# A change to a kernel

A Trainium2 kernel in raw Bass. Each change is traced through the code before it is run; then its result is given, and at the end why.

## The inputs

From the reference program:

~~~python
D_MODEL = 1024
BATCH = 1
SEQ = 512
DEPTH = 1
HEAD_DIM = 64
Q_BLOCK = 128
A_HEADS = 4
A_PATTERNS = ((128, 1), (512, 4), (2048, 16))
A_GROUPS = 3
A_WIDTH = A_HEADS * HEAD_DIM
B_HEADS = 4
B_WIDTH = B_HEADS * HEAD_DIM
IDX_HEADS = 4
IDX_DIM = 64
TOPK_MAX = 256
C_HEADS = 4
C_WIDTH = C_HEADS * HEAD_DIM
C_LORA_W = 32
C_LORA_A = 32
C_LORA_G = 64
C_LORA_V = 16
C_IN = 3 * C_WIDTH + C_LORA_W + C_LORA_A + C_LORA_G
C_GN_EPS = 64e-5
D_HEADS = 4
D_INNER = D_HEADS * HEAD_DIM
D_GROUPS = 2
D_STATE = 64
D_CONV = 4
D_CHUNK = 128
D_XBC = D_INNER + 2 * D_GROUPS * D_STATE
D_NORM_EPS = 1e-5
N_BRANCH = 4
BRANCH_WIDTH = 256
N_EXPERT_GROUPS = 4
EXPERTS_PER_GROUP = 8
N_EXPERTS = N_EXPERT_GROUPS * EXPERTS_PER_GROUP
TOP_K_EXPERTS = 2
D_EXPERT = 512
MOE_BLOCK = 128
LN_EPS = 1e-5
DEEPNORM_ALPHA = (2 * DEPTH) ** 0.25
DEEPNORM_BETA = (8 * DEPTH) ** -0.25
IN_WIDTH = sum(size for _, size in IN_SEGMENTS)
_first_inputs = first_inputs
_narrow_inputs = first_inputs
def setup_inputs(seed=0):
    out = dict(first_inputs(seed))
    for name, value in second_inputs(seed + 1).items():
        if name != "x":
            out[name + "_2"] = value
    return out
def setup_inputs(seed=0):
    import zlib
    import numpy as np
    out = dict(_drawn_inputs(seed))
    spreads = {}
    factors = {'ctx_2': 8.0,
     'c_ctx_2': 5.579,
     'b_ada_2': 8.0,
     'g_attn_2': 8.0,
     'w_in_2': 3.884,
     'g_qa_2': 8.0,
     'w_uq_2': 8.0,
     'g_kva_2': 8.0,
     'w_ukv_2': 6.491,
     'g_mla_q_2': 8.0,
     'g_mla_k_2': 8.0,
     'g_na_q_2': 8.0,
     'g_na_k_2': 8.0,
     'rpb_2': 8.0,
     'w_mla_o_2': 6.539,
     'w_na_o_2': 4.628,
     'w_out_2': 3.965,
     'g_mlp_2': 6.758}
    for name, (base, spread) in spreads.items():
        noise = np.random.default_rng([zlib.crc32(name.encode()), seed]).standard_normal(out[name].shape)
        drawn = base * np.exp(spread * noise) if base else spread * noise
        out[name] = jnp.asarray(drawn.astype(out[name].dtype))
    for name, factor in factors.items():
        out[name] = (out[name] * factor).astype(out[name].dtype)
    return out
~~~

## The kernel

This version passes the check below. Parts that the changes do not touch are left out, as marked.

~~~python
from contextlib import ExitStack
import concourse.bass as bass
from concourse import mybir
F32 = mybir.dt.float32
I32 = mybir.dt.int32
U32 = mybir.dt.uint32
ALU = mybir.AluOpType
ACT = mybir.ActivationFunctionType
AX = mybir.AxisListType.X
P = 128
BANK = 512
BANKS = 8
T = 512
TT = T // P
# ... lines 15 to 20 left out
TILE = DK * BANK
# ... lines 22 to 40 left out
LN_EPS = 1e-5
ALPHA = 2.0 ** 0.25
# ... lines 43 to 48 stand in the diff
class Route:
    def __init__(self, dest, gate, expert, order):
        self.dest, self.gate, self.expert, self.order = dest, gate, expert, order
class Group:
    def __init__(self, pe, evac, on, tile=None, after=(), needs=(), other=None, pool="", reads=(), dma=False, into=None):
        self.dma, self.awaited, self.into, self.bank = dma, None, into, None
        self.pe, self.evac, self.on, self.tile, self.other = pe, evac, on, tile, other
        self.after, self.needs, self.pool, self.reads = tuple(after), tuple(needs), pool, tuple(reads)
class Entry:
    def __init__(self, head, parts, n, turns, masks=None):
        self.head, self.parts, self.n, self.turns, self.masks = head, parts, n, turns, masks
class Quad:
    def __init__(self, steps, weigh, out, width):
        self.steps, self.weigh, self.out, self.width = steps, weigh, out, width
def on_scalar(eng):
    return isinstance(eng, bass.BassScalarEngine)
class Signals:
    def __init__(self, nc, stage):
        self._nc, self._stage, self._made = nc, stage, {}
    def __getitem__(self, name):
# ... lines 69 to 84 stand in the diff
        self.eng.wait_ge(self.sem, self.n)
    def post(self, ins):
        self.n += 1
        ins.then_inc(self.sem, 1)
class Stage:
    def __init__(self, nc, name):
        self.nc, self.name = nc, name
    def __enter__(self):
        self.ctx = ExitStack()
        self.sig = Signals(self.nc, self.name)
        return self
# ... lines 96 to 103 stand in the diff
        self.bufs = [ring[:, i, :] for i in range(RING)]
        self.tiles, self.groups_done = tiles, groups_done
        self.slot, self.prior, self.turn = [], [], []
        newest, uses = {}, {}
        for i, allowed in enumerate(slots):
            if i == held[1] + 1:
                newest[held[0]] = held[1]
            s = min(allowed, key=lambda x: newest.get(x, -1))
            self.slot.append(s)
            self.prior.append(newest.get(s))
            newest[s] = i
            uses[s] = uses.get(s, 0) + (tiles[i][3] if len(tiles[i]) > 3 else 1)
            self.turn.append(uses[s])
        self.landed = [nc.alloc_semaphore(name=f"weights_landed{s}") for s in range(1 + max(max(x) for x in slots))]
        self.issued, self.taken = 0, 0
        self.last_group = {}
# ... lines 120 to 122 left out
    def load(self, sp):
        while self.issued < len(self.tiles):
# ... lines 125 to 127 left out
            if self.prior[i] is not None and self.prior[i] not in self.last_group:
# ... lines 129 to 131 left out
            parts = src if isinstance(src, list) else [src]
            if self.prior[i] is not None:
                sp.wait_ge(self.groups_done, self.last_group[self.prior[i]])
            k = view.shape[1] // len(parts)
            for x, part in enumerate(parts):
                sp.dma_start(view[:, x * k:(x + 1) * k, :], part).then_inc(self.landed[self.slot[i]], 16)
            self.issued += 1
    def arrived(self, pe, i):
        pe.wait_ge(self.landed[self.slot[i]], 16 * self.turn[i])
# ... lines 141 to 144 left out
def group(pe, evac, on, tile=None, after=(), needs=(), other=None, pool="", reads=(), dma=False, into=None):
    return Group(pe, evac, on, tile, after, needs, other, pool, reads, dma, into)
# ... lines 147 to 157 left out
def products(M, name, groups, tiles=0, pools=ALL_BANKS, extra=None):
    nc, W = M.nc, M.weights
# ... lines 160 to 167 stand in the diff
            g.landed = g.awaited or sig[f"landed{sum(x.dma for x in groups[:groups.index(g)])}"]
            continue
        if g.into is None:
            tally[g.on] += 1
            g.count = tally[g.on]
        if g.pe:
# ... lines 174 to 176 left out
            if end.bank is None:
# ... lines 178 to 183 left out
            if g.tile is not None:
                W.last_group[g.tile] = base + g.number + 1
            if g.other is not None:
# ... lines 187 to 189 left out
    def wait_moves(eng, of):
        for on in "vsg":
            counts = [g.count for g in of if g.on == on and not g.dma]
            if counts:
                eng.wait_ge(moved[on], max(counts))
        for g in of:
            if g.dma:
                eng.wait_ge(g.landed, 16)
    def over(eng):
        for on in "vs":
            eng.wait_ge(moved[on], tally[on])
    with nc.Block() as block:
# ... lines 202 to 211 left out
        def _(pe):
            seen = -1
            for g in made:
                if g.tile is not None and g.tile > seen:
                    W.arrived(pe, g.tile)
                    seen = g.tile
                if g.other is not None:
                    W.arrived(pe, g.other)
                wait_moves(pe, g.needs)
                if g.before:
                    pe.wait_ge(moved[g.before.on], g.before.count)
                g.pe(pe, g.bank).then_inc(W.groups_done, 1)
# ... lines 224 to 230 stand in the diff
                wait_moves(eng, g.after)
                for r in g.reads:
                    eng.wait_ge(W.groups_done, base + r.number + 1)
                if g.dma:
                    g.evac(eng, None, link).then_inc(g.landed, 16)
                elif g.pe:
                    eng.wait_ge(W.groups_done, base + g.number + 1)
                    g.evac(eng, g.bank, link).then_inc(moved[on], 1)
                else:
                    g.evac(eng, None, link).then_inc(moved[on], 1)
# ... lines 241 to 246 stand in the diff
            if "vector" in then:
# ... lines 248 to 254 left out
        def _(pool):
            if extra and "gpsimd" in extra:
                extra["gpsimd"](pool)
            if any(g.on == "g" for g in groups):
# ... lines 259 to 265 stand in the diff
    if scale is None:
        return eng.tensor_copy(out, in_)
# ... lines 268 to 272 left out
def column_groups(M, tile, c0, width, xT, out, on="v", scale=None, rows=T, evac=None, needs=()):
# ... lines 274 to 278 left out
        def pe(pe_, bank, r0=r0, n=n):
            return matmuls(pe_, bank[0:width, 0:n],
                           [(w[:, j, c0:c0 + width], xT[:, j, r0:r0 + n]) for j in range(k)])
        def ev(eng, bank, link, r0=r0, n=n):
# ... lines 283 to 285 left out
        groups.append(group(pe, ev, on, tile, needs=needs))
    return groups
def four_columns(M, tile, c0, xT, parts, on="v"):
# ... lines 289 to 296 left out
def picked_rows(M, parts, dst, of, on="v"):
# ... lines 298 to 303 left out
def picked_columns(M, parts, dst, of, on="v"):
    return group(lambda pe, bank: pe.matmul(bank[0:4, :], M.pick[:, :], parts, start=True, stop=True),
                 lambda eng, bank, link: move(eng, dst, bank[0:4, :]), on, needs=(of,))
def row_groups(M, tile, c0, width, xT, outs, on="vs", rows=T, evac=None, needs=()):
# ... lines 308 to 311 left out
        def pe(pe_, bank, t=t):
            return matmuls(pe_, bank[:, 0:width],
                           [(xT[:, j, t * P:(t + 1) * P], w[:, j, c0:c0 + width]) for j in range(k)])
        def ev(eng, bank, link, t=t):
# ... lines 316 to 320 left out
def transposes(M, src, dst, rows, cols, on="vs", evac=None, needs=None):
# ... lines 322 to 336 left out
def attend(M, st, name, quads, heads, nk, chunks, bufs=None, pool="scores"):
    slots = 3
    S, PT = bufs or (st.sb(f"{name}_S", [P, slots, heads, nk]), st.sb(f"{name}_PT", [P, 2, 2, chunks, 2 * P]))
# ... lines 340 to 345 left out
    masked = steps[0][2][0].masks is not None
    scored, maxed, exped, normed, turned, weighed = {}, {}, {}, {}, {}, {}
    def score(i):
# ... lines 349 to 355 left out
        def mask(dve, bank, link):
# ... lines 357 to 361 left out
            dve.wait_ge(link.sem, link.n)
# ... lines 363 to 456 left out
    link = Chain(pool, st.sig["made"])
# ... lines 458 to 460 left out
        link(pool.affine_select(out=ap, in_=ap, compare_op=op, fill=fill_value, base=0, pattern=pattern,
                                channel_multiplier=1))
# ... lines 463 to 471 left out
    nc, link = M.nc, Chain(pool, sig["windows"])
    def keep(ap, pattern, base, cm, fill_value):
        link(pool.affine_select(out=ap, in_=ap, compare_op=ALU.is_ge, fill=fill_value, base=base,
                                pattern=pattern, channel_multiplier=cm))
# ... lines 476 to 495 left out
def load_x(M, st):
    sig, ada = st.sig, M.ada
    x_rows = M.mixed[:, :, :, :].rearrange("p i k n -> p (i k n)").rearrange("p (t d) -> p t d", t=TT)
    def sync(sp):
        sp.dma_start(x_rows[:, :, :], M.A["x"].rearrange("o (t p) d -> p (o t) d", p=P)
                     ).then_inc(sig["x_in"], 16)
# ... lines 502 to 504 left out
        link = Chain(pool, sig["pick"])
# ... lines 506 to 514 left out
    def first_pe(pe, bank):
        pe.wait_ge(sig["ident"], 1)
        pe.wait_ge(sig["x_in"], 16)
# ... lines 518 to 540 left out
        def ev(eng, bank, link, r0, n, g=g, x=x, dst=dst, scale=scale):
# ... lines 542 to 574 left out
def branch_a_scores(M, st, qT, kT, S, band, block, stats):
    top = st.sb("top", [P, A_G, TT, A_H])
    gs, done = [], []
    for pair in range(2):
        for g, tiles in ((0, (0, 1)), (0, (2, 3)), (1, range(TT)), (2, range(TT))):
# ... lines 580 to 591 left out
            def masked(dve, bank, link, g=g, tiles=tiles, blocks=blocks, c0=c0, heads=heads):
# ... lines 593 to 598 left out
                dve.wait_ge(link.sem, link.n)
# ... lines 600 to 618 left out
    work = st.sb("work", [P, TT, A_H])
# ... lines 620 to 673 left out
        def scale(dve, _, link, h=h):
# ... lines 675 to 698 left out
        def weigh(pe, bank, pair=pair):
# ... lines 700 to 716 left out
        weighed.append(group(weigh, lambda eng, bank, link, pair=pair: move(eng, oT[:, pair, :], bank), "v",
                             needs=turns[h - 1] + turns[h]))
# ... lines 719 to 764 left out
        def choose(dve, _, link, t=t, n=n):
# ... lines 766 to 774 left out
def branches_ab(M, oT_a, oT_b, big, c_in, c_extra):
    nc = M.nc
    with Stage(nc, "ab") as st:
# ... lines 778 to 783 left out
        S = big[:, 0:A_H * A_COLS].rearrange("p (h n) -> p h n", h=A_H)
        with Stage(nc, "a") as sa:
# ... lines 786 to 816 left out
            values = branch_a_values(M, v)
# ... lines 818 to 847 left out
        link = Chain(pool, st.sig["masks"])
# ... lines 849 to 876 left out
def gate_and_out(M, t0, n, xT, oT, merged, sg, tmp, used, halves, gate_fn=None):
# ... lines 878 to 953 left out
            work = st.sb("work", [P, 4096 + 2048 + 8192])
# ... lines 955 to 959 left out
def branch_c(M, st, oT, big, work, pc, level, corner, upper, upper_eq, eye, heads, pair, reset, cols, mu, lora,
             merged, gates, ssm):
    A, sig, W = M.A, st.sig, M.weights
    def part(a, k):
        return work[:, a:a + k * T].rearrange("p (k n) -> p k n", k=k)
    def squares(a):
# ... lines 966 to 998 left out
        def pe_corners(pe, bank, par=par):
# ... lines 1000 to 1006 left out
        outer.append(group(pe_corners, lambda eng, bank, link, par=par: eng.tensor_tensor(
            MT[:, par, :, :, :].rearrange("p t h n -> p (t h) n"), bank.rearrange("p (x n) -> p x n", n=CH),
            corner[:, :].unsqueeze(1).to_broadcast([P, 8, CH]), ALU.mult), "v", needs=ready, after=ready))
# ... lines 1010 to 1026 left out
    made = tuple(rows + outer)
# ... lines 1028 to 1042 left out
def rwkv_operands(M, pc, mu, mix, steps, cols, lora, heads, pair, reset, r_hat, a_hat, b_hat, k_hat, rk, decay, ends,
# ... lines 1044 to 1070 left out
        def pe_gates(pe, bank, i=i):
# ... lines 1072 to 1076 left out
        gated.append(group(pe_gates, lambda act, bank, link, i=i: act.activation(
            g_rows[:, 2 * i:2 * i + 2, :].rearrange("p t n -> p (t n)"), bank, ACT.Copy), "s", needs=(lows,)))
# ... lines 1079 to 1082 left out
    squared = group(None, keys, "v", after=tuple(mixed[2:4]))
# ... lines 1084 to 1119 left out
    def hats(dve, _, link):
# ... lines 1121 to 1126 left out
        dve.wait_ge(link.sem, link.n)
# ... lines 1128 to 1140 left out
    def product(q, left, right, ev, on, needs, after=()):
# ... lines 1142 to 1176 left out
def rwkv_scan(M, r_hat, a_hat, ends, b_rows, k_rows, v_rows, NT, RBT, RKT, inv_T, u0, u, state, faded, y, made,
# ... lines 1178 to 1180 left out
    def clear(dve, _, link):
        link.post(dve.memset(u[:, :, :], 0.0))
        link(dve.memset(state[:, :, :, :], 0.0))
        return dve.memset(faded[:, :, :], 0.0)
    cleared = group(None, clear, "v", after=inverted)
    steps, states, lasts = [[cleared]], (cleared,), []
    for c in range(NCH):
# ... lines 1188 to 1190 left out
        def pe_u0(pe, bank, t=t, pb=pb, now=now, mine=mine):
# ... lines 1192 to 1198 left out
        def pe_u(pe, bank, t=t, pb=pb):
# ... lines 1200 to 1205 left out
        def pe_y(pe, bank, t=t, pb=pb, now=now, mine=mine):
# ... lines 1207 to 1218 left out
        def fade(dve, _, link, par=par, c=c):
# ... lines 1220 to 1225 left out
            dve.wait_ge(link.sem, link.n)
            return last
        fades = group(None, fade, "v", after=states)
        def pe_state(pe, bank, t=t, pb=pb):
# ... lines 1230 to 1236 left out
        def advance(dve, bank, link, par=par, c=c):
# ... lines 1238 to 1244 left out
            dve.wait_ge(link.sem, link.n)
            return last
        moved = group(pe_state, advance, "v", needs=(second,), after=(fades,))
# ... lines 1248 to 1251 left out
def rwkv_output(M, sig, y, v_rows, g_rows, bonus, sq, s, gw, gb, eps, scanned):
# ... lines 1253 to 1269 left out
    roots = [group(None, lambda act, _, link, i=i: act.activation(
        s[:, 1, 8 * i:8 * i + 8], s[:, 1, 8 * i:8 * i + 8], ACT.Sqrt, bias=eps[:, :], scale=1.0 / HD), "s",
        after=(counted[i],)) for i in range(2)]
# ... lines 1273 to 1287 left out
class Ssm:
    def __init__(self, M, st, big, work):
        self.M, self.sig = M, st.sig
        self.pre = big[:, 0:4 * T].rearrange("p (c n) -> p c n", c=4)
        self.wts = big[:, 2048:6144].rearrange("p (h s n) -> p h s n", h=2, s=TT)
        self.L_all = big[:, 6144:8192].rearrange("p (h n) -> p h n", h=4)
        self.chain = big[0:4, 2048:2048 + 6 * T].rearrange("p (i n) -> p i n", i=6)
        z = 6144
        self.silu_z = work[:, z + 6144:z + 7168].rearrange("p (t n) -> p t n", t=TT)
        self.dt_parts = work[:, z + 7168:z + 7680]
        self.dt_raw = self.dt_parts[0:4, :]
        self.xbc = work[:, 0:2048].rearrange("p (c n) -> p c n", c=4)
        self.x_rows = work[:, 2048:3072].rearrange("p (t n) -> p t n", t=TT)
        self.xdt = work[:, 3072:4096].rearrange("p (t n) -> p t n", t=TT)
        self.y = work[:, z:z + 1024].rearrange("p (t n) -> p t n", t=TT)
        self.fade = work[:, z + 1024:z + 2048].rearrange("p (a n) -> p a n", a=2)
        self.sq = work[:, z + 2048:z + 3072].rearrange("p (x n) -> p x n", x=8)
        self.dtl = work[0:4, z + 3072:z + 4096].rearrange("p (a n) -> p a n", a=2)
        self.small = st.sb("small", [4, 2])
        self.cw = st.sb("cw", [P, 4, 4])
        self.cb = st.sb("cb", [P, 4])
        self.skip = st.sb("skip", [P, 4])
        self.nw = st.sb("nw", [P, 256])
        self.mask = st.sb("mask", [P, P])
        self.dtl_rows = st.sb("dtl_rows", [P, 2, TT, 4])
        self.s = st.sb("d_s", [P, 2, 8])
        self.eps = st.sb("d_eps", [P, 1])
# ... lines 1315 to 1322 left out
    def landed(self, sp):
        sp.wait_ge(self.sig["ssm_in"], 6 * 16)
    def constants(self, pool):
        link = Chain(pool, self.sig["ssm_masks"])
        link(pool.memset(self.mask[:, :], 1.0))
        link(pool.affine_select(out=self.mask[:, :], in_=self.mask[:, :], compare_op=ALU.is_ge, fill=0.0,
                                base=0, pattern=[[1, P]], channel_multiplier=-1))
        link(pool.memset(self.eps[:, :], 1e-5))
    def projections(self, t0, free):
        M = self.M
# ... lines 1333 to 1344 left out
    conv, made, spread_ = mamba_conv(M, ssm)
# ... lines 1346 to 1444 left out
        def weigh(dve, bank, link, h=h, s=s, i=i, n=n):
# ... lines 1446 to 1473 left out
def merge_groups(M, tile_of, xT, oT, merged, sg, tmp, tiles, needs=(), free=()):
# ... lines 1475 to 1501 left out
def merged_parts(M, t0, xT, oT, merged, S, made, R, p1, sg, tmp, begun=0):
# ... lines 1503 to 1535 left out
        S = four_sums(st.sb("rows", [P, TILE]))
        made = row_sums(row_quarters(xT), S)
# ... lines 1538 to 1540 left out
def half_transposes(M, src, dst, r, on="vs", needs=(), after=(), evac=None):
    gs = []
    for j in range(0, DK, 2):
        def pe(pe_, bank, j=j):
# ... lines 1545 to 1549 left out
        def ev(eng, bank, link, j=j):
# ... lines 1551 to 1560 left out
def row_sums(a, S, after=()):
# ... lines 1562 to 1572 left out
def seven(M, ta, tb, a, S, made, R, p1, out, done=None, after=None, free=()):
# ... lines 1574 to 1576 left out
    made = made or [()] * 4
    old = after or [()] * 2
    def product(x, left, right, ev, on, needs, after=(), alone=False):
# ... lines 1580 to 1582 left out
    def pair(left, right, ev, on, needs, after=lambda x: (), alone=False):
        return [product(x, left, right, lambda eng, bank, link, x=x: ev(eng, bank, link, x), on, needs, after(x), alone)
                for x in range(2)]
    def right(i, reads, after=()):
# ... lines 1587 to 1643 left out
        sig = st.sig
# ... lines 1645 to 1673 left out
class Context:
    def __init__(self, M, st):
        flat = M.mixed[:, :, :, :].rearrange("p i k n -> p (i k n)")
        self.low = flat[:, 0:TC * D].rearrange("p (t d) -> p t d", d=D)
        self.x = flat[:, TC * D:].rearrange("p (t d) -> p t d", d=D)
        self.q, self.ckv = self.low[:, :, 0:Q_LORA], self.low[:, :, Q_LORA:D]
        self.hT = M.ctx_hT
        self.k_r = st.sb("c_k_r", [P, TC, ROPE])
        self.nq = st.sb("c_nq", [P, TC, NA_W])
        self.g = st.sb("c_g", [P, DK])
        self.gain = st.sb("c_gain", [P, DK, 2])
        self.token = st.sb("token", [P, TT], I32)
        self.sig = st.sig
def keys_in(M, tile, hT, ckv, k_r, needs=()):
# ... lines 1688 to 1691 left out
def mixer_out(M, merged, route):
    nc, A, C = M.nc, M.A, M.context
    with Stage(nc, "wout") as st:
        sig = st.sig
# ... lines 1696 to 1698 left out
        S = four_sums(merged[:, :, :].rearrange("p t d -> p (t d)"))
# ... lines 1700 to 1702 left out
        M.early = t0 + 2
# ... lines 1704 to 1717 left out
        made = row_sums(a, S, tuple(top + rest))
        out, ends, _ = seven(M, t0, t0 + 1, a, S, made, R, [parts[:, x_, 4, :] for x_ in range(2)],
                             lambda x_, i, j: parts[:, x_, 2 * i + j, :], done)
# ... lines 1721 to 1735 left out
        roots = [group(None, lambda act, _, link, t=t: act.activation(
# ... lines 1737 to 1740 left out
        stores = [group(None, lambda act, _, link, t=t: act.dma_start(M.x1[t * P:(t + 1) * P, :], x[:, t, :]), "s",
# ... lines 1742 to 1748 left out
        squares = Squares([C.low[:, t, :] for t in range(TC)])
        work, scaled_ = rms_groups(M, st, "c_rms", C.x, TC, 1, D, load=lambda t: sig[f"c_x{t}"], share=squares)
# ... lines 1751 to 1762 left out
def router(M, st, route, t0, turned):
    A, C, sig = M.A, M.context, st.sig
# ... lines 1765 to 1793 left out
    def load(sp):
        sp.wait_ge(sig["clear"], 1)
# ... lines 1796 to 1818 left out
    def tokens(pool):
        link = Chain(pool, sig["made"])
        pool.memset(w[:, :, :], 0.0).then_inc(sig["clear"], 1)
# ... lines 1822 to 1833 left out
        link(pool.affine_select(out=strict[:, :], in_=strict[:, :], compare_op=ALU.is_gt, fill=0.0,
                                base=0, pattern=[[1, P]], channel_multiplier=-1))
# ... lines 1836 to 1944 left out
PAIRS, QUADS = 8, 4
HEAVY = 2 * PAIRS
BLOCKS = PAIRS + QUADS
# ... lines 1948 to 1951 left out
def experts(M, route):
    nc = M.nc
    slot_rows = M.y_slot.rearrange("(p n) d -> n p d", n=NBLK)
    M.ctx_rows = M.ctx_kept.enter_context(nc.sbuf_tensor("ctx_rows", [P, TC * D], F32, side="right"))
    M.ctx_gain = M.ctx_kept.enter_context(nc.sbuf_tensor("ctx_gain", [P, 3, DK, 2], F32, side="right"))
    with Stage(nc, "moe") as st:
        sig, W = st.sig, M.weights
# ... lines 1959 to 1975 left out
        last = max(j for j, g in enumerate(filler[-1]) if g.tile is not None) + 1
# ... lines 1977 to 1980 left out
        def two(pe, bank, left, tile, cols, chunks):
            wa, wb = W.view(tile), W.view(tile + 1)
            for k in range(chunks):
                ends = dict(start=k == 0, stop=k == chunks - 1)
# ... lines 1985 to 1997 left out
        def turn_x(n, half):
            def pe(pe_, bank):
                if half == 0:
                    pe_.wait_ge(sig[f"x_in{n % 2}"], 16 * (n // 2 + 1))
# ... lines 2002 to 2007 left out
        def store(act, n):
            act.dma_start(slot_rows[n], y[:, n % 2, :]).then_inc(sig[f"y_out{n % 2}"], 16)
        def silu(act, bank, n):
            if n:
                store(act, n - 1)
            return act.activation(sg[:, n % 2, :], bank, ACT.Silu)
        def out(eng, bank, n, half):
            if n >= 2:
                eng.wait_ge(sig[f"y_out{n % 2}"], 16 * (n // 2))
            return move(eng, y[:, n % 2, half * BANK:(half + 1) * BANK], bank)
        full, downs = slice(0, BANK), ()
        def product(n, what, left, cols, chunks, evac, on, needs, after):
            tile = index[what, n, 0]
            if PAIRS <= n < BLOCKS:
# ... lines 2022 to 2026 left out
            if n == BLOCKS:
# ... lines 2028 to 2033 left out
        for n in range(BLOCKS + 1):
# ... lines 2035 to 2040 left out
            if n < BLOCKS:
# ... lines 2042 to 2053 left out
            if PAIRS <= n < BLOCKS:
# ... lines 2055 to 2059 left out
            if n < BLOCKS:
                gs += turned[n + 1]
            gs += here[:len(here) // 2] + [flip] + here[len(here) // 2:]
            if PAIRS <= n < BLOCKS:
                gs += [part for f in range(2) for part in (down[0][f], down[1][f])] + slots[0]
                gs += [part for f in range(2, 4) for part in (down[0][f], down[1][f])]
            elif n < BLOCKS:
# ... lines 2067 to 2069 left out
        def gathers(pool):
# ... lines 2071 to 2073 left out
            for n in range(BLOCKS + 1):
                if n >= 2:
                    pool.wait_ge(W.groups_done, base + turned[n - 2][1].number + 1)
                pool.indirect_dma_start(out=xg[:, n % 2, :], out_offset=None, in_=M.x1,
# ... lines 2078 to 2083 stand in the diff
        gs.insert(gs.index(downs[1]) + 1, group(None, store_last, "s", after=downs))
        kept = max(i for i in range(at) if W.slot[i] == RING)
# ... lines 2086 to 2107 left out
def spare_experts(M, st, route, slot_rows, idx, xg, xgT, sg, h, hT, y, loose, main):
# ... lines 2109 to 2133 left out
    def gpsimd(pool):
        def body(n):
            pool.wait_ge(sig["x_turned"], n)
            pool.indirect_dma_start(out=xg, out_offset=None, in_=M.x1,
                                    in_offset=bass.IndirectOffsetOnAxis(idx[:, BLOCKS + n:BLOCKS + n + 1], 0)
                                    ).then_inc(sig["x_in"], 16)
        passes(pool, body)
    def tensor(pe, over):
# ... lines 2142 to 2146 left out
        def body(n):
            over(pe)
            pe.wait_ge(sig["x_in"], n * 16)
# ... lines 2150 to 2179 left out
    def scalar(act):
        def body(n):
# ... lines 2182 to 2188 left out
            act.wait_ge(sig["y_out"], (n - 1) * 16)
            act.wait_ge(main["y_out0"], 16 * (BLOCKS // 2 + 1))
            act.activation(y, y_ps, ACT.Copy).then_inc(sig["y"], 1)
            act.wait_ge(sig["y"], n + 2)
            act.dma_start(slot_rows[n + BLOCKS], y).then_inc(sig["y_out"], 16)
            if n % PASS == 0:
                act.wait_ge(sig["y_out"], n * 16)
# ... lines 2196 to 2203 stand in the diff
            dve.wait_ge(sig["u_done"], n + 1)
            dve.tensor_copy(xgT.rearrange("p m n -> p (m n)"), x_ps).then_inc(sig["x_moved"], 1)
# ... lines 2206 to 2213 left out
def combine_groups(M, st, x, yg, loaded):
    A, route, sig = M.A, M.route, st.sig
    g = st.sb("ln2", [P, 2, D])
    stats = st.sb("stats", [P, TT, 2, 6])
# ... lines 2218 to 2223 stand in the diff
                    out=yg[:, c, t, :], out_offset=None, in_=M.y_slot,
                    in_offset=bass.IndirectOffsetOnAxis(route.dest[:, c, t:t + 1], 0)
# ... lines 2226 to 2258 left out
TC = CTX // P
TA = (T + CTX) // P
MH, QK, NOPE, ROPE = 8, 96, 64, 32
Q_LORA, KV_LORA = 768, 256
OFF_CQ = 2 * D
OFF_CKV = OFF_CQ + Q_LORA
OFF_NA = OFF_CKV + KV_LORA + ROPE
NA_W = 512
DFF = 4 * D
GRID_W, ROWS = 64, 8
# ... lines 2269 to 2289 left out
class Squares:
    def __init__(self, bufs):
        self.bufs, self.last = bufs, ()
def rms_groups(M, st, name, x, tiles, heads, d, gain=None, rope=None, made=None, load=None, out=None, share=None,
               rope_tmp=None, lags=(0, 1, 1, 2, 2), chunks=None):
    if share is None:
# ... lines 2296 to 2300 left out
    out = x if out is None else out
    if rope is not None:
        tmp = st.sb(f"{name}_tmp", [P, 4, heads, 8]) if rope_tmp is None else rope_tmp
# ... lines 2304 to 2307 left out
    def square(act, link, t):
        if load is not None:
# ... lines 2310 to 2314 left out
    def scale(dve, link, t):
# ... lines 2316 to 2320 left out
        if gain is not None:
# ... lines 2322 to 2336 left out
    squares, sums, roots, scales, turns = [], [], [], [], []
# ... lines 2338 to 2353 left out
    for t in range(tiles + lags[-1]):
        now = [steps[t - lag] for steps, lag in zip((squares, sums, roots, scales, turns), lags)
               if 0 <= t - lag < len(steps)]
        work += now
        if chunks is not None:
            chunks.append(now)
    return work, turns + scales[len(turns):]
def scaled(eng, out, in_, scale, bias=None):
    if on_scalar(eng):
        if bias is None:
            return eng.activation(out, in_, ACT.Copy, scale=scale)
        return eng.activation(out, in_, ACT.Identity, scale=scale, bias=bias)
    if bias is None:
        return eng.tensor_scalar(out, in_, scale, None, ALU.mult)
    return eng.tensor_scalar(out, in_, scale, bias, ALU.mult, ALU.add)
class Ada:
    RUN = 10
    AT = 2 * RUN
    def __init__(self, M, st):
        nc, A, sig = M.nc, M.A, st.sig
        self.made, self.runs = 0, 0
        self.rows = st.sb("ada_rows", [P, 2, BANK])
        self.b = st.sb("ada_b", [P, LAYERS, 6 * DK])
        self.cs = st.sb("ada_cs", [P, DK, self.AT + 32])
        self.pick = st.sb("ada_pick", [P, 2 * self.RUN])
        self.c, self.sig = st.sb("ada_c", [P, 2, DK]), sig
# ... lines 2380 to 2384 left out
    def constants(self, pool):
        link = Chain(pool, self.sig["ada_pool"])
# ... lines 2387 to 2447 left out
def stream_norm(M, layers, hT):
    nc, A = M.nc, M.A
    with Stage(nc, "norm_in") as st:
        sig = st.sig
        g = st.sb("g", [P, 2 * LAYERS, DK])
        x_in = M.x_rows[:, :].rearrange("p (t d) -> p t d", d=D)
        yg = st.sb("yg", [P, 2, TT, D])
        x = yg[:, 0, :, :]
        (low, low_work, keys, ups, values, saves), context_load = late_context(M, st)
        weighed, first, made, gather, combine_gains = combine_groups(M, st, x_in, yg, lambda t: M.x_landed[t])
# ... lines 2458 to 2462 left out
                sp.dma_start(g[:, 2 * l + 1, :], A["g_mlp_2"][l]).then_inc(sig["small"], 16)
            sp.wait_ge(sig[f"y{TT - 1}"], 32)
        ctx_turned = modulated(M, M.mod[1], TC, M.ctx_rows[:, :].rearrange("p (t d) -> p t d", t=TC), M.ctx_gain[:, 2, :, :],
                               0, M.ctx_hT, s=1)
        low[0].needs += tuple(ctx_turned)
        pad = pad_bias(M, st)
        def pool_work(pool):
            gather(pool)
            pad(pool)
        def gain(eng, link, l, n, out):
# ... lines 2473 to 2479 left out
        squares, done = rms_groups(M, st, "rms", x_in, TT, 1, D, made=made, out=x,
                                share=Squares([yg[:, 1, i, :] for i in range(2)]))
# ... lines 2482 to 2498 stand in the diff
    gs = []
# ... lines 2500 to 2544 left out
def latent_attention(M, L, l, hT, y, sums):
    nc, A, half = M.nc, M.A, TILE // 2
    yT, work_rows = y[:, 0, :, :], y[:, 1, :, :].rearrange("p k n -> p (k n)")
    with Stage(nc, f"mla{l}") as st:
# ... lines 2549 to 2561 left out
        squares = Squares([work_rows[:, i * Q_LORA:(i + 1) * Q_LORA] for i in range(2)])
# ... lines 2563 to 2572 left out
        def small(sp):
            for i, name in enumerate(("rope_cos", "rope_sin")):
                for t in range(TT):
                    sp.dma_start(rope[:, i, t, :, :],
                                 bass.AP(A[name].tensor, t * WIN * TT * ROPE // 2,
                                         [[TT * ROPE // 2, WIN], [ROPE // 2, TT], [GRID_W * TT * ROPE // 2, 2],
# ... lines 2579 to 2583 left out
        context = [group(None, lambda pool, _, link: pool.dma_start(
                       kT[:, :, T:T + CTX], M.ctx_k[l].rearrange("p (h n) -> p h n", h=MH)), "g", dma=True),
                   group(None, lambda pool, _, link: pool.dma_start(
                       v[:, TT:TA, :], M.ctx_v[l].rearrange("p (t n) -> p t n", t=TC)), "g", dma=True)]
# ... lines 2588 to 2602 left out
        def stacked(dve, _, link):
            dve.wait_ge(small_landed, (4 + 2 * TT) * 16)
            if l:
                dve.wait_ge(M.x_stored, 16 * TT)
# ... lines 2607 to 2640 left out
        ups = []
        for x in range(2):
            def ev(eng, bank, link, t, x=x):
# ... lines 2644 to 2648 left out
                eng.wait_ge(link.sem, link.n)
# ... lines 2650 to 2743 left out
def neighbourhood_attention(M, L, l, hT, yT, sums):
    nc, A = M.nc, M.A
    with Stage(nc, f"na{l}") as st:
# ... lines 2747 to 2761 left out
        squares = Squares([S_rows[:, 0, x, :] for x in range(2)])
# ... lines 2763 to 2988 left out
def second_product(M, t0, hidden, hT, gt, sums, x_rows, pieces, ended, gate):
# ... lines 2990 to 3023 left out
    for k in range(parts):
# ... lines 3025 to 3027 left out
        def add(n, x, left, right, needs, then=None, after=()):
            v = V[n, x]
            def ev(eng, bank, link, k=k):
# ... lines 3031 to 3033 left out
                if then is None:
# ... lines 3035 to 3061 left out
        def both(n, left, right, needs, then=None, after=lambda x: ()):
            gs.extend(add(n, x, left, right, needs, then if ends else None, after(x) if ends else ())
# ... lines 3064 to 3104 left out
def layer_output(M, layers, l, hT, y):
    L, last, W = layers[l], l == LAYERS - 1, M.weights
    with Stage(M.nc, f"out{l}") as st:
# ... lines 3108 to 3119 left out
        squares = Squares([flat[:, 2 * TILE + i * D:2 * TILE + (i + 1) * D] for i in range(2)])
# ... lines 3121 to 3126 left out
        key_loads, key_work, key_turned, key_saves = ([], [], [], []) if l else late_keys(
            M, st, sums[:, 2 * BANK:TILE], sums[:, TILE:2 * TILE])
# ... lines 3129 to 3136 stand in the diff
        complete = [(blocks[1][a][-3], blocks[1][a][-1], blocks[1][b][-3], blocks[1][b][-1]) for a, b in ((0, 2), (1, 4))]
        top, rest = (half_transposes(M, merged, hT, r, needs=complete[r]) for r in range(2))
        gs += blocks[1][0] + loaded[0:2] + sum(blocks[1][1:4], []) + top + blocks[1][4] + loaded[2:4]
# ... lines 3140 to 3152 left out
        work, scaled_ = halves_normed(M, st, "rms", x, [(ends[t, 0], ends[t, 1]) for t in range(TT)], xn, squares)
        def evac(eng, dst, bank, j):
            return scaled(eng, dst, bank, L.gain2[:, j, 0:1], L.mod[:, 3 * DK + j, 0:1])
        top2, rest2 = (half_transposes(M, xn, hT, r, needs=scaled_[r], evac=evac) for r in range(2))
# ... lines 3157 to 3160 left out
        gate2 = gate_row_groups(M, L.mod, 5 * DK, 0, gt, after=tuple(ends.values()))
# ... lines 3162 to 3169 left out
        stores = [group(None, lambda act, _, link, t=t: act.dma_start(target(t), x[:, t, :]), "s", after=ready[t],
                        dma=True) for t in range(TT)]
        if not last:
            for store in stores:
                store.awaited = M.x_stored
            nxt = layers[l + 1]
            xn2 = flat[:, 2 * BANK:2 * BANK + TILE].rearrange("p (t d) -> p t d", d=D)
            squares = Squares([flat[:, 2 * BANK + TILE + i * D:2 * BANK + TILE + (i + 1) * D] for i in range(2)])
            work, scaled_ = halves_normed(M, st, "next", x, ready, xn2, squares)
# ... lines 3179 to 3181 left out
            top, rest = (half_transposes(M, xn2, hT, r, needs=scaled_[r], after=old, evac=evac) for r in range(2))
# ... lines 3183 to 3185 left out
        products(M, f"out_p{l}", gs + stores, tiles=24)
# ... lines 3187 to 3200 left out
def late_tiles(A):
    w = A["w_in_2"][1]
    keys, values = weight_tiles(w, OFF_NA + NA_W, OFF_NA + 3 * NA_W)
    return weight_tiles(w, OFF_CKV, OFF_NA) + [keys] + weight_tiles(A["w_ukv_2"][1], 0, MH * 2 * HD, D) + [values]
# ... lines 3205 to 3211 left out
def deep_order():
# ... lines 3213 to 3220 left out
    for n in range(PAIRS, BLOCKS):
# ... lines 3222 to 3225 left out
    at = first_slot(BLOCKS)
    order += [("gate", BLOCKS, 0), ("up", BLOCKS, 0)] + here(at, at + 1) + [("down", BLOCKS, 0)]
    return order, places
def context_sections(M, st, tile):
    A, sig = M.A, st.sig
    C = M.context
# ... lines 3232 to 3237 left out
    squares = Squares(flat[2:4])
# ... lines 3239 to 3276 left out
    def normed(name, l, i, n, made=None, wait=None):
        work, done = rms_groups(M, st, name, x, TC, 1, D, made=made, load=wait, out=xn, share=squares)
# ... lines 3279 to 3281 left out
    def latent_rows(l, t):
# ... lines 3283 to 3286 left out
        low_work, low = rms_groups(M, st, f"ckv{l}", ckv, TC, 1, KV_LORA, share=squares)
# ... lines 3288 to 3290 left out
        ups = []
# ... lines 3292 to 3327 left out
    def landed(dve, _, link):
# ... lines 3329 to 3333 left out
    low_work, ups, keys, kT, v = latent_rows(0, tile(3))
# ... lines 3335 to 3419 left out
def late_context(M, st):
# ... lines 3421 to 3427 left out
    squares = Squares([sq[:, i, :] for i in range(2)])
# ... lines 3429 to 3432 left out
    low_work, low = rms_groups(M, st, "c_ckv", ckv, TC, 1, KV_LORA, made=[(a,) for a in kv], share=squares)
# ... lines 3434 to 3438 left out
    ups = []
    for half in range(2):
        def ev(eng, bank, link, t, half=half):
# ... lines 3442 to 3446 left out
            eng.wait_ge(link.sem, link.n)
# ... lines 3448 to 3456 left out
def late_keys(M, st, early, late):
# ... lines 3458 to 3460 left out
    squares = Squares([late[:, TC * (MH * QK + NA_W) + i * MH * QK:TC * (MH * QK + NA_W) + (i + 1) * MH * QK]
                       for i in range(2)])
    head_gain, col_gain = st.sb("k_head_gain", [P, QK]), st.sb("k_col_gain", [P, 1])
    loads = [group(None, lambda act, _, link, dst=dst, src=src: act.dma_start(dst, src), "s", dma=True)
# ... lines 3465 to 3468 left out
    k_work, k_made = rms_groups(M, st, "late_k", rows, TC, MH, QK, head_gain[:, :], made=[loads[0:2]] * TC, share=squares)
    nk_work, nk_made = rms_groups(M, st, "late_nk", near, TC, MH, HD, made=[loads[2:5]] * TC, share=squares)
# ... lines 3471 to 3477 left out
    saves = [group(None, lambda act, _, link, dst=dst, src=src: act.dma_start(dst, src), "s", after=of, dma=True)
             for dst, src, of in ((M.ctx_k[1], early[0:QK, 0:MH * CTX], k_turned), (M.ctx_nk[1], nkT, nk_turned))]
    return loads, k_work + nk_work + k_turned + nk_turned, k_turned + nk_turned, saves
def by_slot(sections, places, slots):
    out = [[] for _ in range(slots)]
    for i, section in enumerate(sections):
        end = places[i + 1] if i + 1 < len(places) else slots - 1
        held = max([j for j, g in enumerate(section) if g.tile is not None], default=-1) + 1
# ... lines 3486 to 3490 left out
def second_block(M):
    nc, A = M.nc, M.A
    with Stage(nc, "layers") as st:
# ... lines 3494 to 3499 left out
        M.ctx_kept.close()
# ... lines 3501 to 3507 left out
def program(nc, A, out):
    M = Machine(nc, A, out)
    with ExitStack() as ctx:
# ... lines 3511 to 3538 left out
        for what, n, q in deep_order()[0]:
# ... lines 3540 to 3545 left out
            elif n < BLOCKS:
# ... lines 3547 to 3566 left out
        M.rpb_pad = [nc.dram_tensor(f"rpb_pad{l}", [MH * ROWS * RPB_RUN], F32).ap() for l in range(LAYERS)]
# ... lines 3568 to 3573 stand in the diff
        M.slot_token = nc.dram_tensor("slot_token", [P * NBLK, 1], I32).ap()
# ... lines 3575 to 3582 left out
        with Stage(nc, "mixers") as st:
# ... lines 3584 to 3596 left out
            M.x_rows = M.ctx_kept.enter_context(nc.sbuf_tensor("x_rows", [P, TILE], F32, side="right"))
# ... lines 3598 to 3608 left out
def rope_tables():
# ... lines 3610 to 3612 left out
    angles = np.stack([(t // GRID_W).astype(np.float32)[:, None] * freq,
                       (t % GRID_W).astype(np.float32)[:, None] * freq], axis=1)
# ... lines 3615 to 3642 left out
~~~

## The check

Each version is built for the chip and then run in the instruction-level simulator with its race detector on. The run must end, and the outputs must be finite and agree with the reference within bounds. A version can fail by a data race, a semaphore race, a deadlock, NaN or inf, wrong values, a read of memory that it has not written, or a refusal by the build. The simulator fills memory that was never written with NaN and refuses most reads of bytes that still belong to an earlier tile. The race detector takes semaphore waits and drains, with what follows from them, as order. Queue order serves between TensorE's matmuls and transposes, except in the row-tile case below; on another engine it does not order a compute instruction's write after an earlier compute instruction's read, whatever the distance. It also counts as data races, when nothing orders them, two engines on one PSUM bank and 32-partition quadrant, reads included; two matmuls from different row tiles of one tiling mode into one bank and quadrant; and two Pool instructions in which different Q7 cores both read or both write the same 16 partitions, the cores being counted from each operand's start partition. A wait on an engine's compute instruction covers its earlier compute instructions. Most reads of SBUF or PSUM bytes last written under another tensor's name are refused, padding included.

## Change 1, to the kernel above

~~~diff
--- before.py
+++ after.py
@@ -43,6 +43,9 @@
 class Machine:
     def __init__(self, nc, A, out):
         self.nc, self.A, self.out, self.groups = nc, A, out, 0
+        self.moved = {on: nc.alloc_semaphore(name=f"moved_{on}") for on in "vsg"}
+        self.chains = {on: nc.alloc_semaphore(name=f"chain_{on}") for on in "vsg"}
+        self.tally, self.links = dict(v=0, s=0, g=0), dict(v=0, s=0, g=0)
 class Layer:
     def __init__(self, mod):
         self.mod = mod
@@ -69,16 +72,9 @@
         if name not in self._made:
             self._made[name] = self._nc.alloc_semaphore(name=f"{self._stage}_{name}")
         return self._made[name]
-    retired = []
-    def close(self):
-        self.retired.extend(self._made.values())
-        if len(self.retired) > 120:
-            self._nc.clear_and_free_semaphores(list(self.retired))
-            self._nc.all_engine_barrier()
-            self.retired.clear()
 class Chain:
-    def __init__(self, eng, sem):
-        self.eng, self.sem, self.n = eng, sem, 0
+    def __init__(self, eng, sem, n=0):
+        self.eng, self.sem, self.n = eng, sem, n
     def __call__(self, ins):
         self.n += 1
         ins.then_inc(self.sem, 1)
@@ -96,8 +92,6 @@
     def sb(self, name, shape, dt=F32):
         return self.ctx.enter_context(self.nc.sbuf_tensor(f"{self.name}_{name}", shape, dt))
     def __exit__(self, *e):
-        if e[0] is None:
-            self.sig.close()
         self.ctx.close()
 class Weights:
     def __init__(self, nc, ring, tiles, slots, held, groups_done):
@@ -160,8 +154,7 @@
     sig, base = Signals(nc, name), M.groups
     then = (extra or {}).get("then", {})
     used = {pool: [] for pool in pools}
-    moved = {"v": sig["moved_v"], "s": sig["moved_s"], "g": sig["moved_g"]}
-    tally = {"v": 0, "s": 0, "g": 0}
+    moved, tally = M.moved, M.tally
     made = []
     for g in groups:
         if g.dma:
@@ -224,7 +217,7 @@
             if "tensor" in then:
                 then["tensor"](pe, over)
         def mover(eng, on):
-            link = Chain(eng, sig["chain_" + on])
+            link = Chain(eng, M.chains[on], M.links[on])
             for g in groups:
                 if g.on != on:
                     continue
@@ -241,6 +234,7 @@
             for g in groups:
                 if g.dma and g.on == on and g.awaited is None:
                     eng.wait_ge(g.landed, 16)
+            M.links[on] = link.n
         @block.vector
         def _(dve):
             mover(dve, "v")
@@ -259,7 +253,6 @@
                 mover(pool, "g")
             if "gpsimd" in then:
                 then["gpsimd"](pool)
-    sig.close()
 def move(eng, out, in_, scale=None):
     if on_scalar(eng):
         return eng.activation(out, in_, ACT.Copy, scale=1.0 if scale is None else scale)
@@ -2078,6 +2071,7 @@
                                         in_offset=bass.IndirectOffsetOnAxis(idx[:, n:n + 1], 0)
                                         ).then_inc(sig[f"x_in{n % 2}"], 16)
         mark = st.sb("mark", [1, 1])
+        M.y_landed = [sig[f"y_out{i}"] for i in range(2)]
         def store_last(act, _, link):
             store(act, BLOCKS)
             return act.activation(mark[:, :], M.ident[0:1, 0:1], ACT.Copy)
@@ -2196,8 +2190,6 @@
         for name, n in (("silus", 2), ("h_moved", 2), ("y", 2)):
             act.sem_inc(sig[name], n)
         passes(act, body)
-        for i in range(2):
-            act.wait_ge(main[f"y_out{i}"], 16 * (BLOCKS // 2 + 1 - i))
     def vector(dve):
         def body(n):
             dve.wait_ge(sig["x_turned"], n + 1)
@@ -2218,6 +2210,8 @@
     mv = st.sb("mv", [P, TT, 2])
     rs = st.sb("ln2_rs", [P, TT])
     def gather(pool):
+        for i, landed in enumerate(M.y_landed):
+            pool.wait_ge(landed, 16 * (BLOCKS // 2 + 1 - i))
         for t in range(TT):
             for c in range(2):
                 pool.indirect_dma_start(
@@ -2482,17 +2476,20 @@
         turned = modulated(M, layers[0].mod, TT, x, layers[0].gain1, 0, hT, needs=[(a, *scales) for a in done],
                            by_row=True)
         stored = M.x_lat.rearrange("(c t b) d -> b c t d", b=2, t=TT)
-        stores = [group(None, lambda act, _, link, b=b: act.dma_start(
-                      stored[b], x_in[b * GRID_W:(b + 1) * GRID_W, 0:TT, :]), "s", after=sum(made, ()), dma=True)
-                  for b in range(2)]
+        stores = [[group(None, lambda act, _, link, b=b, t=t: act.dma_start(
+                       stored[b][:, t, :], x_in[b * GRID_W:(b + 1) * GRID_W, t, :]), "s", after=made[t], dma=True)
+                   for b in range(2)] for t in range(TT)]
+        for store in sum(stores, []):
+            store.awaited = M.x_first
         scaled_, squares = [g for g in squares if g.on == "v"], [g for g in squares if g.on == "s"]
         sums, roots, lasts = [first[i] for i in (0, 2, 5, 8)], [first[i] for i in (1, 3, 6, 9)], [m[0] for m in made]
         low_s, low_v = [g for g in low_work if g.on == "s"], [g for g in low_work if g.on == "v"]
         work = ctx_turned + weighed + low + low_s + [sums[0], roots[0]] + low_v + keys + [*scales]
         save_nk, save_nv, save_v, save_k = saves
-        work += [sums[1], roots[1], lasts[0], squares[0], sums[2]] + ups[:3] + [roots[2], lasts[1]] + ups[3:]
-        work += [sums[3], squares[1], roots[3], lasts[2], save_nk, save_v, save_k, scaled_[0], squares[2], lasts[3]]
-        work += [values[0], scaled_[1], squares[3], scaled_[2], *stores, values[1], save_nv, scaled_[3]]
+        work += [sums[1], roots[1], lasts[0], squares[0], *stores[0], sums[2]] + ups[:3] + [roots[2], lasts[1]] + ups[3:]
+        work += [sums[3], squares[1], *stores[1], roots[3], lasts[2], save_nk, save_v, save_k, scaled_[0], squares[2]]
+        work += [*stores[2], lasts[3], values[0], scaled_[1], squares[3], *stores[3], scaled_[2], values[1], save_nv]
+        work += [scaled_[3]]
         work += turned
         products(M, "norm_p", work, tiles=4, extra={"sync": load, "gpsimd": pool_work})
 def gate_row_groups(M, mod, chunk, s, out, after=()):
@@ -3129,8 +3126,7 @@
         gs = key_loads + made + blocks[0][0] + gate1 + spread(sum(blocks[0][1:], []), key_work) + key_saves
         final = [blocks[0][4][-1], blocks[1][4][-1]]
         def load_rows(act, t):
-            if l:
-                act.wait_ge(M.x_stored, 16 * TT)
+            act.wait_ge(*((M.x_stored, 16 * TT) if l else (M.x_first, 2 * 16 * TT)))
             return act.dma_start(x[:, t, :], stream_rows(M, t))
         loaded = [group(None, lambda act, _, link, t=t: load_rows(act, t), "s", reads=(final[t // 2],), dma=True)
                   for t in range(TT)]
@@ -3568,6 +3564,7 @@
         M.weights = Weights(nc, ring, tiles, slots, held, nc.alloc_semaphore(name="groups_done"))
         M.scratch_L = nc.dram_tensor("scratch_L", [4, T], F32).ap()
         M.x_stored = nc.alloc_semaphore(name="x_stored")
+        M.x_first = nc.alloc_semaphore(name="x_first")
         M.x_landed = [nc.alloc_semaphore(name=f"x_landed{t}") for t in range(TT)]
         M.x1 = nc.dram_tensor("x1_rows", [T, D], F32).ap()
         M.x_lat = nc.dram_tensor("x_lat", [T, D], F32).ap()
~~~

### Trace

1. Hunks in order.
 - `Machine` gains six semaphores (`moved_*`, `chain_*`), plus `tally` and `links`.
 - `Signals.close` goes, with its `clear_and_free_semaphores` and `all_engine_barrier`. `Chain` takes a start value. `Stage.__exit__` no longer closes signals.
 - `products` uses `M.moved`, `M.tally` and `M.chains`, stores `M.links[on] = link.n`, and drops `sig.close()`.
 - `experts` publishes `M.y_landed`. `spare_experts` loses its final ACT waits on `y_out0/1`. `gather` on Pool gets them.
 - `stream_norm` splits 2 stores into 8, each carrying `awaited = M.x_first`, and moves them earlier.
 - `load_rows` waits on `M.x_first` for layer 0. `program` allocates `x_first`.

2. Persistent `moved`. In the first product with, say, 5 vector groups, counts are 1..5 and `moved_v` ends at 5. In the next product the first vector group gets `tally["v"]` = 6 and `wait_moves` waits for 6, which only that group's `then_inc(moved[on], 1)` can supply. DMA groups `continue` before the tally and post to `g.landed`, so they shift neither side. Could an `into` group post without being counted? The `mover` loop skips only on `g.on != on`, so such a group must have an `on` outside "vsg", or the old local counts would already have been off. The line `if g.into is None:` agrees with that.

3. Persistent chains. `Chain(eng, M.chains[on], M.links[on])` starts at the old total. With 7 links in one product and 3 in the next, waits run 8, 9, 10, and the explicit `dve.wait_ge(link.sem, link.n)` reads the running value. `post` raises `n` as well. A product with no Pool groups never calls the Pool mover, and its `links["g"]` stays put. Only one engine increments each chain, so no foreign increment can meet a wait. Closed by `M.links[on] = link.n`.

4. `over` reads `tally[on]` as it is traced, when all groups of this product have been counted. The spare passes call `over(pe)` within that product, so the total is right.

5. Semaphore supply. The Trainium skill's overview gives 256 per NeuronCore. Signals are now never returned. Each product saves three `moved` and up to three `chain` names, but stage names and `landed{i}` accumulate: `out0` alone has key loads, saves and four row loads. Most of the allocation lines are left out, so the total cannot be formed. A residual build risk remains.

6. The removed barrier. It ran only when more than 120 signals had retired, so it cannot have been what orders every stage against the next. The wait that goes with the freeing of semaphores is not needed once nothing is cleared.

7. `y_landed`. BLOCKS = 8 + 4 = 12, so main stores run n = 0..12: seven on `y_out0`, six on `y_out1`. The gather waits 16·(6+1−0) = 112 and 16·(6+1−1) = 96, the full totals. The DRAM read of `y_slot` rows from the main blocks therefore follows their landing.

8. Source side of those stores. `out` waits 16·(n//2) before rewriting a half: at n = 12 it needs 96 on `y_out0`, and at n = 11 it needs 80 on `y_out1`. The last store of each half thus has its full wait only in Pool's `gather`, apart from the conditional spare body. Tile `y` dies with stage "moe", and "norm_in" allocates afresh. Can another engine write there first? `yg` is written by Pool after its waits. `weighed` precedes `low` in `work`, which carries order to DVE and later consumers. Early loads on the sync queue lie in left-out lines, so this stays possible but unproved.

9. New store order in `work`. `stores[0]` follows `lasts[0]`, `stores[1]` follows `lasts[1]`, `stores[2]` follows `lasts[2]`, and `stores[3]` follows `lasts[3]`. Each waits `made[t]`, whose first element is `lasts[t]`. No producer stands behind its own store, so ACT cannot block itself here.

10. Shapes. `stored[b][:, t, :]` is 64 rows by 1024. `x_in[b * GRID_W:(b + 1) * GRID_W, t, :]` is 64 partitions by 1024. For b = 1 the source starts at partition 64. These are plain HWDGE copies from ACT, which is legal.

11. Count on `x_first`: 8 DMAs · 16 = 128, and `2 * 16 * TT` = 128. The Trainium skill's DMA page warns that partial sums of a shared semaphore identify no single DMA. This wait takes the full total, so the `x_lat` reads in layer 0 are ordered after all writes.

12. The source of the same stores. Before the change `awaited` was None, and the mover's closing lines `if g.dma and g.on == on and g.awaited is None: eng.wait_ge(g.landed, 16)` held ACT until `x_in` had been read. Now all eight stores are skipped there. `x_in` is `M.x_rows`, held by `M.ctx_kept`, and `second_block` runs `M.ctx_kept.close()`, after which its 4096 floats (16 KiB per partition, at the right side) are free. Who next waits on `x_first`? Only `load_rows` in `layer_output`, after `latent_attention` and `neighbourhood_attention` of layer 0.

13. Does something else order the reads? Completion of later ACT compute instructions says nothing of an earlier DMA: the DMA page makes the completion semaphore the ordering available, and a drain of the issuing engine is not that semaphore. In layer 1 the code has exactly such a guard: `if l: dve.wait_ge(M.x_stored, 16 * TT)` in `stacked`. It is skipped for l = 0, and no `x_first` counterpart is added.

14. Are the freed bytes written in layer 0? The layer stages hold `kT` (8·(T+CTX) floats, 24 KiB if CTX is 256), `v`, a three-slot score buffer, `PT`, rope rows, `hT`, `y` and the weight ring. `work_rows` is already borrowed from `y[:, 1]`, which suggests a tight fit under the roughly 208 KiB per partition that the SBUF page leaves. The full layout is left out, so the overlap is likely, not certain. If it exists, no wait on `x_first` orders a write there by DVE, ACT, Pool or a load after the store's read of `x_rows`.

15. Weighing. Counters, gather totals, shapes and store positions hold. Two places lose a source-side completion wait: `y` of the experts, largely covered through the gather, and `x_rows`, with no wait on `x_first` until the output stage. The second is the stronger fault. Semaphore exhaustion at build is a smaller risk. The forecast is a data race between the `x_lat` stores' reads of freed `x_rows` and the first layer's writes, with a pass if no early buffer reaches those bytes.

Verdict before the run: it fails with a data race (chance of passing: 42 in 100).

### Result

The version failed with a data race.

~~~text
RaceCondition: Single-core race (core 0)
WRITE(norm_in_c_sq) without proper synchronization with prior op READ(moe_y) that updates moe_y_out1 to 96, but this WRITE only waited on moe_y_out1 >= 80. The prior op is SDMA packets on HWDGE queue of Activation (qActDynamicHW) engines 0,1,2,3,4,5,6,7,8,9,10,11,12,13,14,15 (#21 on engine 0).
Prior Instruction I-14819 : ACT DMACopy wait:S[groups_done]>=772 out=[dt.float32@y_slot_set+11264:[[29696, 128], [1, 1024]]] in=[dt.float32@moe_y_set+1024:[[2048, 128], [1, 1024]]] queue=qActDynamicHW mode=Copy oob_is_err=True cce_op=AluOpType.bypass single_packet=False ant_dge_precooked=True  update:S[moe_y_out1]+=16
Current Instruction I-15536 : ACT Activation wait:S[moved_s]>=446 out=[dt.float32@norm_in_c_sq_set:[[512, 128], [1, 256]], dt.float32@norm_in_c_ckv_ss_set:[[2, 128], [1, 1]]] in=[dt.float32@norm_in_c_ckv_set:[[512, 128], [1, 256]], 0, 1, 0] func=ActivationFunctionType.Square  update:S[chain_s]++1
~~~

## Trying a fix

Step 8 of the trace names this hazard and leaves it unproved. I-14819 stores the second half of `moe_y`, 1024 floats in, and brings `moe_y_out1` to 96; it is the store of n = 11. I-15536 is ACT's `Square` into `norm_in_c_sq`, in bytes of the closed stage, and ACT had only reached 16 · (11 // 2) = 80 through `out`. The diff took `act.wait_ge(main[f"y_out{i}"], ...)` out of `spare_experts`; the new waits in `gather` are on Pool, and nothing makes that `Square` follow them. A repair has to finish both counts, 112 and 96, before stage "moe" gives up its memory, so the ACT waits go back. Steps 12 and 13 find the same slip at `x_rows`: its stores are exempted by `awaited`, so they need their full count before `M.ctx_kept.close()`.

~~~diff
--- before.py
+++ after.py
@@ -2191,4 +2191,6 @@
             act.sem_inc(sig[name], n)
         passes(act, body)
+        for i in range(2):
+            act.wait_ge(main[f"y_out{i}"], 16 * (BLOCKS // 2 + 1 - i))
     def vector(dve):
         def body(n):
@@ -2492,5 +2494,6 @@
         work += [scaled_[3]]
         work += turned
-        products(M, "norm_p", work, tiles=4, extra={"sync": load, "gpsimd": pool_work})
+        products(M, "norm_p", work, tiles=4, extra={"sync": load, "gpsimd": pool_work, "then": {
+            "gpsimd": lambda pool: pool.wait_ge(M.x_first, 2 * 16 * TT)}})
 def gate_row_groups(M, mod, chunk, s, out, after=()):
     gs = []
~~~

ACT again sees 112 and 96 before the expert stage ends, and Pool waits for all 8 · 16 = 128 of `x_first` at the end of the `norm_p` block. No store depends on Pool work behind that wait, so no cycle forms. Both cures rest on the end of a block ordering the other engines, which is likely because the earlier ACT-only waits relied on it. No semaphore is added. A further race hidden behind the first remains the main risk. Chance of passing: 80 in 100.

The patched version passed the check.

The run confirms that with both hunks no race is reported; the patched version was not run on a chip. The restored ACT waits cure the `moe_y` fault and take back that deletion. For the reported race this cure does not rest on the end of a block, as the try says of both: the waits and the `Square` are both on ACT, so ACT passes 112 and 96 before it writes. Nor do the counts have to be full before the stage gives up its memory; they have to be full before the first write into the freed bytes. The waits kept in `gather` then likely repeat it. The `x_first` wait was not tested alone: "they need their full count" guesses at left-out layout, and it may add order not needed. That both hunks order other engines rests on the end of a block.

## Why change 1 failed

The deciding rule is on the Trainium skill's DMA page: the full completion count shows that a DMA has finished with its bytes, and a smaller count does not. Before the change ACT itself waited for both full counts at the end of `spare_experts`, ahead of the next stage's reuse. Waits on Pool do not bind ACT unless ACT is ordered after them. On a chip the store could read overwritten rows into `y_slot`; not run.

The trace in hindsight. Right outcome, mainly by a wrong cause: steps 12 to 15 rest it on `x_rows`, while the message names `moe_y`. Step 8 came nearest, with the right 80 at n = 11.

Step 8 is false where `weighed` before `low` in `work` "carries order to DVE and later consumers": no such order reached the ACT `Square`. Step 15 is false in "largely covered through the gather", for the same reason. It also errs in calling the `x_rows` loss the stronger fault and in forecasting a pass if no early buffer reaches those bytes: the reported failure lay in `moe_y`.

The `x_rows` doubt rested on left-out layout. The patched version adds an `x_first` wait beside the other cure, so its run does not show whether that doubt was real. The semaphore doubt of step 5 is settled for the build: the version ran.

To carry over. When a completion wait that guards a DMA's source moves to another engine, check the next writes of every engine into the freed bytes, those of the engine that lost the wait first, and see that each is ordered after the last store's full count.
